# A change to a kernel

A Trainium2 kernel in raw Bass. Each change is traced through the code before it is run; then its result is given, and at the end why.

## The inputs

From the reference program:

~~~python
D_MODEL = 1024
BATCH = 1
SEQ = 512
DEPTH = 1
GRID_W = 64
CTX_LEN = 256
HEAD_DIM = 64
ATTN_Q_HEADS = 8
ATTN_KV_HEADS = 2
ATTN_GROUP = ATTN_Q_HEADS // ATTN_KV_HEADS
WINDOW = 128
ATTN_BLOCK = 128
ROPE_BASE = 10000.0
DN_HEADS = 8
DN_HEAD_DIM = 64
CONV_W = 3
CHUNK = 64
N_DIR = 2
D_FF = 4 * D_MODEL
EPS = 1e-6
NEG_INF = -1e30
ATTN_WIDTH = ATTN_Q_HEADS * HEAD_DIM
KV_WIDTH = ATTN_KV_HEADS * HEAD_DIM
DN_WIDTH = DN_HEADS * DN_HEAD_DIM
IN_SPLITS = (ATTN_WIDTH, KV_WIDTH, KV_WIDTH, DN_WIDTH, DN_WIDTH, DN_WIDTH, DN_WIDTH,
             N_DIR * DN_HEADS, N_DIR * DN_HEADS, D_MODEL, D_MODEL)
IN_WIDTH = 4 * DN_WIDTH + ATTN_WIDTH + 2 * KV_WIDTH + 2 * N_DIR * DN_HEADS + 2 * D_MODEL
DEPTH_2 = 2
POOL_WIDTH = 512
POOL_WINDOWS = (2, 4, 8, 16)
POOL_GROUPS = len(POOL_WINDOWS)
POOL_GC = POOL_WIDTH // POOL_GROUPS
N_HEADS = 4
V_DIM = 2 * HEAD_DIM
QK_WIDTH = N_HEADS * 2 * HEAD_DIM
ATTN_WIDTH_2 = N_HEADS * V_DIM
MIX_WIDTH = POOL_WIDTH + ATTN_WIDTH_2
def setup_inputs(seed=0):
    out = dict(first_inputs(seed))
    for name, value in second_inputs(seed + 1).items():
        if name != "x":
            out[name + "_2"] = value
    return out
def setup_inputs(seed=0):
    import zlib
    import numpy as np
    out = dict(_drawn_inputs(seed))
    spreads = {}
    factors = {'ctx': 3.89,
     'g_norm1': 2.672,
     'q_norm_g': 8.0,
     'k_norm_g': 8.0,
     'attn_sink': 8.0,
     'dn_norm_g': 5.29,
     'g_mix_2': 7.854,
     'g_mlp_2': 4.124,
     'lam_q2_2': 5.594,
     'g_subln_2': 22.165}
    for name, (base, spread) in spreads.items():
        noise = np.random.default_rng([zlib.crc32(name.encode()), seed]).standard_normal(out[name].shape)
        drawn = base * np.exp(spread * noise) if base else spread * noise
        out[name] = __import__('jax').numpy.asarray(drawn.astype(out[name].dtype))
    for name, factor in factors.items():
        out[name] = (out[name] * factor).astype(out[name].dtype)
    return out
~~~

## The kernel

This version passes the check below. Parts that the changes do not touch are left out, as marked.

~~~python
from contextlib import ExitStack
from itertools import cycle
import numpy as np
import concourse.bass as bass
from concourse import mybir
F32 = mybir.dt.float32
F32R = mybir.dt.float32r
BF16 = mybir.dt.bfloat16
ALU = mybir.AluOpType
ACT = mybir.ActivationFunctionType
AXX = mybir.AxisListType.X
P = 128
KT = 8
T = 512
TC = 256
# ... lines 16 to 37 left out
class Sig:
# ... lines 39 to 44 left out
    def also(self, name):
        self.at[name] = self.n
# ... lines 47 to 53 left out
class Banks:
# ... lines 55 to 59 left out
    def take(self, name, among=None, width=1):
        among = list(among or self.use)
        b = among[self.n % len(among)]
        self.n += 1
        old = {self.tenant[x] for x in range(b, b + width)} - {None}
        for x in range(b, b + width):
            self.tenant[x] = name
        self.at[name] = b
        return [s[o] for o in sorted(old, key=str) for s in self.by if o in s.at]
# ... lines 69 to 73 left out
def build(nc, I, out):
    ctx = ExitStack()
    with ctx:
# ... lines 77 to 81 left out
        acc = sig("tensor_done")
# ... lines 83 to 85 left out
        come = {n: sig(f"in_{n}") for n in ("par1", "ident", "x", "cx", "cst", "par2", "cs1", "cst2", "cx2", "rope", "wpl",
# ... lines 87 to 93 left out
        xT = sb("xT", [P, KT, T])
# ... lines 95 to 99 left out
        ones = sb("ones", [P, P])
        rs = sb("rs", [P, T])
        sq = sb("sq", [P, 2, T])
        mi = sb("mi", [P, 16])
        REST = 18432
        def region(names):
            st = ExitStack()
# ... lines 107 to 116 left out
        ps = Banks(psum, (act, dve))
# ... lines 118 to 128 left out
        def Q2(name, layer):
            a, w = po2[name]
            return par2[:, layer, a:a + w]
# ... lines 132 to 135 left out
        def of(tile, at=0, sl=slice(None)):
            return lambda k: pair(tile, at + k, sl)
# ... lines 138 to 232 left out
        final = {x[0]: n for n, x in enumerate(pieces)}
# ... lines 234 to 236 left out
        def sync_loads(e):
            for name, k, src, w, before in loads:
                if before in final:
                    e.wait_ge(*lo[final[before]])
# ... lines 241 to 277 left out
        def pe_tile(e, n, groups, kt=KT, middle=None):
            lhs = pe_piece(e, n)
            for i, (name, rhs, w, ready) in enumerate(groups):
                for t in ps.take(name):
                    e.wait_ge(*t)
                product(e, ps[name][:, 0:w], lhs, rhs, kt, name, ready, middle if i == len(groups) - 1 else None)
            acc.also(("used", n))
# ... lines 285 to 308 left out
        def act_silu_c(e, tag, c, u, waits):
# ... lines 310 to 314 left out
            e.activation(u, u, ACT.Exp, scale=-1.0).then_inc(*act())
# ... lines 316 to 345 left out
        def pe_ada_t(e, i):
            e.wait_ge(*act["ada", i])
            if i == 0:
                e.wait_ge(*come["ident"]["in"])
# ... lines 350 to 360 left out
        def dve_ada(e, i):
# ... lines 362 to 367 left out
            e.tensor_tensor(o, o, bias.rearrange("p (m o) -> p m o", o=1).to_broadcast([P, 4, 2]), ALU.add).then_inc(
                *dve(("mod", i)))
        def dve_gain(e, o, m, part_, j, g):
            e.scalar_tensor_tensor(o, m[:, part_ * 8:part_ * 8 + 8, j], 1.0, g, ALU.add, ALU.mult).then_inc(*dve())
        def act_square(e, tag, k, x, bufs):
            if k > 1:
                e.wait_ge(*dve[tag, "sum", k - 1])
            e.activation(bufs[min(k, 1)], x, ACT.Square).then_inc(*act((tag, "sq", k)))
        def dve_square_sum(e, tag, k, bufs):
            e.wait_ge(*act[tag, "sq", k])
            if k > 1:
                e.wait_ge(*dve[tag, "sum", k - 1])
            e.tensor_tensor(bufs[0], bufs[0], bufs[1], ALU.add).then_inc(*dve((tag, "sum", k)))
        def pe_stat(e, tag, n, bufs, among=None):
            for t in ps.take((tag, "st"), among):
                e.wait_ge(*t)
            e.wait_ge(*dve[tag, "sum", KT - 2])
            e.matmul(ps[tag, "st"][:, 0:n], ones[:, :], bufs[0], start=True, stop=False)
            e.wait_ge(*act[tag, "sq", KT - 1])
            e.matmul(ps[tag, "st"][:, 0:n], ones[:, :], bufs[1], start=False, stop=True).then_inc(*acc((tag, "st")))
        def act_root(e, name, o, src, scale):
            e.activation(o, src, ACT.Ln, scale=scale, bias=eps[0:o.shape[0], :]).then_inc(*act(name))
            e.wait_ge(*act.prev())
            e.activation(o, o, ACT.Exp, scale=-0.5).then_inc(*act((name, "root")))
        def act_rms(e, tag, n, o):
            e.wait_ge(*acc[tag, "st"])
            act_root(e, (tag, "st"), o, ps[tag, "st"][:, 0:n], 1.0 / 1024)
            act.also((tag, "rs"))
# ... lines 396 to 399 left out
        def act_norm(e, tag, bv, dst, bufs, ks=range(KT)):
            for k in ks:
                e.wait_ge(*dve[tag, "y", k])
                e.activation(dst[:, 0, k, :], bufs[k % 4], ACT.Identity, bias=bv(k)).then_inc(*act((tag, "hi", k)))
# ... lines 404 to 406 left out
        def dve_norm_steps(e, tag, x, r, av, bv, dst, bufs, stats=None):
            e.wait_ge(*act[stats or tag, "rs"])
            e.wait_ge(*dve.prev())
            for k in range(KT + 2):
# ... lines 411 to 416 left out
                if k >= 2:
                    e.wait_ge(*act[tag, "hi", k - 2])
                    e.scalar_tensor_tensor(dst[:, 1, k - 2, :], bufs[(k - 2) % 4], bv(k - 2),
                                           dst[:, 0, k - 2, :].bitcast(F32), ALU.add, ALU.subtract).then_inc(
                        *dve((tag, k - 2)))
        def act_head(e, name, dst, src, s, square, waits=()):
# ... lines 423 to 430 left out
            e.activation(s, src, ACT.Square).then_inc(*act(name))
# ... lines 432 to 439 left out
        def dve_head_scale(e, name, dst, g, r):
            e.wait_ge(*act[(name, "bd"), "root"])
            e.scalar_tensor_tensor(dst, dst, g, r, ALU.mult, ALU.mult).then_inc(*dve((name, "scaled")))
# ... lines 443 to 447 left out
        def dve_head_turn(e, name, n, dst, tables, r):
# ... lines 449 to 453 left out
            e.tensor_tensor(dst, dst, r, ALU.add).then_inc(*dve((name, "end")))
# ... lines 455 to 469 left out
        def pool_start(e):
            e.dma_start(par1[:, :], I["par1"]).then_inc(*come["par1"]("in", 16))
            e.dma_start(C("ident"), I["consts"][:, 0:128]).then_inc(*come["ident"]("in", 16))
            e.dma_start(xT[:, :, :], I["xT"]).then_inc(*come["x"]("in", 16))
            e.memset(ones[:, :], 1.0).then_inc(*pool("ones"))
# ... lines 475 to 477 left out
            e.dma_start(cx, I["ctxT"]).then_inc(*come["cx"]("in", 16))
            e.wait_ge(*raw_in[load_slot["ada", 3]]["ada", 3])
            e.dma_start(cst[:, 128:CW], I["consts"][:, 128:CW]).then_inc(*come["cst"]("in", 16))
            e.dma_start(cs1, I["rope1"]).then_inc(*come["cs1"]("in", 16))
            e.dma_start(par2[:, :, :], I["par2"]).then_inc(*come["par2"]("in", 16))
            e.wait_ge(*come["cx"]["in"])
            for k in range(KT):
                if k > 3:
                    e.wait_ge(*acc["c1", "st", k - 4])
# ... lines 487 to 489 left out
        def act_first_squares(e, ks):
            for k in ks:
                if k > 3:
                    e.wait_ge(*acc["x1", "st", k - 4])
                e.activation(bufs_x[k % 4], xT[:, k, :], ACT.Square).then_inc(*act(("x1", "sq", k)))
        def pe_first_sums(e, tag, sig_, ks):
            n, bufs = first_squares[tag]
            for k in ks:
# ... lines 498 to 500 left out
                e.wait_ge(*sig_[tag, "sq", k])
                e.matmul(ps[tag, "st"][:, 0:n], ones[:, :], bufs[k % 4], start=k == 0, stop=k == KT - 1).then_inc(
                    *acc((tag, "st", k)))
            acc.also((tag, "st"))
        def tensor_in(e):
# ... lines 506 to 508 left out
            e.wait_ge(*pool["ones"])
# ... lines 510 to 516 left out
        def scalar_in(e):
# ... lines 518 to 521 left out
            e.wait_ge(*come["x"]["in"])
# ... lines 523 to 538 left out
        def vector_in(e):
# ... lines 540 to 559 left out
            e.wait_ge(*come["cst"]["in"])
# ... lines 561 to 594 left out
        def tensor_qkv(e):
# ... lines 596 to 610 left out
            for m in range(4):
                pe_tile(e, 3 + m, [(("q", m), of(hh), T, None)])
                if m == 0:
                    pe_v_turn(e)
                    e.wait_ge(*come["cst"]["in"])
                    pe_head_sum(e, "k", T, sq[:, 0, :])
                    pe_head_sum(e, "kc", TC, s_kc)
                if m == 1:
                    e.wait_ge(*come["cs1"]["in"])
# ... lines 620 to 633 left out
        def act_conv(e, n, m, j, k, dst):
# ... lines 635 to 637 left out
            e.activation(dst, ps[n, m, k][:, 0:dst.shape[1]], ACT.Identity, scale=w[:, 12 + j:13 + j]).then_inc(
                *act(("conv", n, m, k)))
        def dve_conv(e, n, m, j, k, dst):
            w, src, c = Q("convw"), ps[n, m, k], dst.shape[1]
            e.wait_ge(*act["conv", n, m, k])
            e.scalar_tensor_tensor(dst[:, 1:c], src[:, 0:c - 1], w[:, j:j + 1], dst[:, 1:c], ALU.mult,
                                   ALU.add).then_inc(*dve())
            e.wait_ge(*dve.prev())
            e.scalar_tensor_tensor(dst[:, 0:c - 1], src[:, 1:c], w[:, 24 + j:25 + j], dst[:, 0:c - 1], ALU.mult,
                                   ALU.add).then_inc(*dve((n, m, k)))
# ... lines 648 to 650 left out
        def scalar_qkv(e):
# ... lines 652 to 660 left out
            for i, (name, x, n) in enumerate(ab_x):
                e.wait_ge(*acc[name])
                e.activation(x, ps[name][0:48, 0:n], ACT.Identity, bias=Q("dtb")[0:48, :]).then_inc(*act(name))
# ... lines 664 to 666 left out
                e.activation(ab_s[i], ab_s[i], ACT.Exp, scale=-1.0).then_inc(*act())
# ... lines 668 to 694 left out
        def vector_qkv(e):
# ... lines 696 to 701 left out
            for i, (name, x, n) in enumerate(ab_x):
# ... lines 703 to 706 left out
                e.scalar_tensor_tensor(x[0:32, :], x[0:32, :], 0.0, s[0:32, :], ALU.max, ALU.add).then_inc(
# ... lines 708 to 733 left out
        def meet(e, own, stage):
            own.also(("end", stage))
            for s in (acc, act, dve, pool):
                if s is not own or s is not acc:
                    e.wait_ge(*s["end", stage])
# ... lines 739 to 783 left out
        def pe_attention_scores(e, i):
# ... lines 785 to 787 left out
            e.wait_ge(*dve[("q", t4), "end"])
# ... lines 789 to 880 left out
        def act_silu(e, f):
# ... lines 882 to 885 left out
            else:
                e.wait_ge(*dve[("q", 3), "end"])
            e.activation(sg[f % 2][:, 0:dst.shape[1]], dst, ACT.Tanh).then_inc(*act(("silu", f)))
        def dve_silu(e, f):
            n, m, _, g, dst = flow(f)
            e.wait_ge(*act["silu", f])
            e.scalar_tensor_tensor(dst, sg[f % 2][:, 0:dst.shape[1]], 1.0, dst, ALU.add, ALU.mult).then_inc(
# ... lines 893 to 921 left out
        def dve_attention_weights(e, i):
# ... lines 923 to 925 left out
            e.tensor_tensor(su, su, es, ALU.add).then_inc(*dve())
# ... lines 927 to 930 left out
        def dve_masks(e):
            e.wait_ge(*lo[final[load_before["att"]]])
# ... lines 933 to 1002 left out
        def vector_gates(e):
            e.wait_ge(*acc["gate"])
            e.wait_ge(*dve[("q", 3), "end"])
            e.tensor_copy(rs[:, 0:192], ps_gate()).then_inc(*dve("gate"))
# ... lines 1007 to 1083 left out
        def dve_unit_scale(e, i):
            n, _, _, _, x = flow(unit[i])
            e.wait_ge(*act[("l2", i), "root"])
# ... lines 1087 to 1247 left out
        def pe_gate_tile(e, m, middle=None):
# ... lines 1249 to 1306 left out
        def vector_delta(e):
# ... lines 1308 to 1311 left out
            e.wait_ge(*(lo[final[before]] if before in final else acc[before]))
# ... lines 1313 to 1323 left out
        def dve_step(e, s, step):
            A, V, Xt, IT = tA[s % 2], tV[s % 2], tXt[s % 3], tIT[s % 3]
            latent = s >= 4
            if step == "differences":
# ... lines 1328 to 1330 left out
                e.tensor_tensor(by_way(A), by_way(sD), masks("mstrict"), ALU.add).then_inc(*dve(("E", s)))
# ... lines 1332 to 1377 left out
            elif step == "d":
                if s < LAST:
                    e.wait_ge(*acc["d", s])
                    e.wait_ge(*dve["Sg", s])
                    e.tensor_tensor(sS, sS, head8(("d", s)), ALU.add).then_inc(*dve(("d", s)))
                    dve.also(("S", s))
                if latent:
                    e.wait_ge(*acc["io", s])
                    e.tensor_tensor(sT2, sT2, head8(("io", s)), ALU.add).then_inc(*dve(("io", s)))
# ... lines 1387 to 1418 left out
        def gpsimd_delta(e):
            before = load_before["scr"]
            e.wait_ge(*(lo[final[before]] if before in final else acc[before]))
            e.memset(heads(sS), 0.0).then_inc(*pool("S"))
            for step, s in events:
# ... lines 1424 to 1438 left out
                elif step == "d" and s >= 4:
                    e.wait_ge(*dve["io", s])
                    for d in range(2):
# ... lines 1442 to 1444 left out
                        else:
                            e.wait_ge(*pool["o", 15 - s])
                            e.tensor_tensor(o, o, half(sT2, d), ALU.add).then_inc(*pool(("o", s)))
                elif step == "z5" and s == LAST:
                    e.wait_ge(*acc["scr2"])
                    e.dma_start(cb1, I["c1"]).then_inc(*come["cb"]("c1", 16))
# ... lines 1451 to 1455 left out
            e.dma_start(cst[:, CW - CW2:CW], I["consts2"]).then_inc(*come["cst2"]("in", 16))
# ... lines 1457 to 1471 left out
        def tensor_merge(e):
# ... lines 1473 to 1475 left out
            for r in range(4):
                for t in ps.take(("yd", r)):
                    e.wait_ge(*t)
                e.wait_ge(*dve["of"])
# ... lines 1480 to 1498 left out
        def scalar_merge(e):
# ... lines 1500 to 1515 left out
            for mt in range(8):
# ... lines 1517 to 1520 left out
                e.activation(sq[:, 0, :], ps["ga", mt], ACT.Sigmoid).then_inc(*act(("ga", mt)))
                e.wait_ge(*acc["gd", mt])
                e.activation(sq[:, 1, :], ps["gd", mt], ACT.Sigmoid).then_inc(*act(("gd", mt)))
                e.wait_ge(*dve["u", mt])
                e.activation(yy[:, 0, mt, :], sq[:, 0, :], ACT.Copy).then_inc(*act(("yy", mt)))
            table(e, SET_EXP_LN)
        def vector_merge(e):
# ... lines 1528 to 1533 left out
            e.wait_ge(*act["of", "root"])
            e.tensor_tensor(of_o, of_o, ssum.rearrange("p (x o) -> p x o", o=1).to_broadcast([P, 32, 64]),
                            ALU.mult).then_inc(*dve("of"))
# ... lines 1537 to 1553 left out
            for mt in range(8):
# ... lines 1555 to 1561 left out
                e.tensor_tensor(sq[:, 0, :], sq[:, 0, :], ps["ba", mt], ALU.mult).then_inc(*dve(("ba", mt)))
# ... lines 1563 to 1565 left out
                e.tensor_tensor(sq[:, 1, :], sq[:, 1, :], ps["bd", mt], ALU.mult).then_inc(*dve(("bd", mt)))
                e.wait_ge(*dve.prev())
                e.tensor_tensor(sq[:, 0, :], sq[:, 0, :], sq[:, 1, :], ALU.add).then_inc(*dve(("u", mt)))
                e.wait_ge(*act["yy", mt])
                e.tensor_tensor(yy[:, 1, mt, :], sq[:, 0, :], yy[:, 0, mt, :].bitcast(F32), ALU.subtract).then_inc(
# ... lines 1571 to 1575 left out
        SQX = [sq[:, i, :] for i in range(2)]
        SQC = [rs[:, 0:TC], rs[:, TC:T]]
        def dve_residual(e, name, x, mt, w, gain):
            e.wait_ge(*acc[name])
            e.scalar_tensor_tensor(x[:, mt, 0:w], ps[name][:, 0:w], gain, x[:, mt, 0:w], ALU.mult, ALU.add).then_inc(
# ... lines 1581 to 1584 left out
        def gate_col(md, part_, mt, j):
            return md[:, part_ * 8 + mt, j:j + 1]
# ... lines 1587 to 1598 left out
        def vector_out1(e):
            e.wait_ge(*dve["ada1"])
            for m in range(8):
                split_lo(e, first["out0"] + m + 2)
                dve_residual(e, ("out", m), xT, m, T, gate_col(mod, 2, m, 0))
                if 0 < m < KT - 1:
                    dve_square_sum(e, "x2", m, SQX)
        def modulation(l, at, n, at_weights, share):
# ... lines 1607 to 1613 left out
            def gpsimd(e):
                e.dma_start(cb, I["c2"]).then_inc(*come["cb"](l, 16))
# ... lines 1616 to 1620 left out
            def scalar(e):
                for i, _ in enumerate(act_silu_c(e, tag, cb, u, [come["cb"][l]])):
# ... lines 1623 to 1625 left out
            def vector(e):
                silu = dve_silu_c(e, tag, cb, u, cb, [come["cb"][l]])
                todo = list(enumerate(jobs))
                for half in range(128):
# ... lines 1630 to 1632 left out
                    for i, (t, j) in todo[:n_ops]:
                        e.wait_ge(*wada_in[t % n][l, t])
                        e.wait_ge(*dve["modulated", l, jobs[i - 1]] if i else dve[tag])
                        e.tensor_tensor_reduce(junk, w[t % n], cb[:, j * 1024:j * 1024 + 1024], 1.0,
                                               Q2("bada", l)[:, t:t + 1], ALU.mult, ALU.add,
                                               mods[:, 1 + l, t, j:j + 1]).then_inc(*dve(("modulated", l, (t, j))))
                        if i == len(jobs) - 1:
                            dve.also(("mods", l))
                            if l:
                                dve.also("ada_slot")
# ... lines 1643 to 1645 left out
                assert not todo
            return gpsimd, scalar, vector
        def dve_gains2(e, l):
            md = mods[:, 1 + l, :, :]
            e.wait_ge(*dve["mods", l])
            dve_gain(e, A1, md, 1, 0, Q2("gmix", l))
            dve_gain(e, A1c, md, 1, 1, Q2("gmix", l))
# ... lines 1653 to 1659 stand in the diff
            def tensor(e, ready):
                beside = aside[3](e) if aside and len(aside) > 3 else iter(())
                for j, h, hid, x, w, bufs, bank in by_size:
                    n = start("u", 0)
                    pe_tiles(e, [n, n + 1], [(tag, "u", 0, m, j) for m in range(2)], of(h), w, by_feature, ready[j])
                for m in range(2):
                    acc.also(("used", start("u", 0) + m))
                for q in range(4):
                    for m in range(8):
                        next(beside, None)
                        if m + 8 * q < 2:
                            continue
                        pe_tile(e, start("u", q) + m, [((tag, "u", q, m, j), of(h), w, None)
                                                       for j, h, hid, x, w, bufs, bank in rows_])
# ... lines 1674 to 1679 stand in the diff
                                middle=(lambda: pe_row_stat(e, (tag, "s"), rows_[1])) if end and len(rows_) > 1 else None)
                        if q == 2 and m == 7:
                            ps.use = range(8 - len(rows_))
                pe_row_stat(e, (tag, "s"), rows_[0])
            def scalar(e, norm):
                e.wait_ge(*dve[norm, KT - 1])
                beside = aside[1](e) if aside else iter(())
                for q in range(4):
                    for m in range(8):
                        split_hi(e, start("u", q) + m + 2)
                        for j, h, hid, x, w, bufs, bank in rows_:
                            r = sq[:, (m + j) % 2, 0:w]
                            e.wait_ge(*acc[tag, "u", q, m, j])
                            i = (8 * q + m) * len(rows_) + j
                            if i > 1:
                                e.wait_ge(*dve[tag, "r", i - 1])
                            e.activation(r, ps[tag, "u", q, m, j][:, 0:w], ACT.Relu).then_inc(
                                *act((tag, "u", q, m, j)))
                            e.wait_ge(*dve[tag, "r2", i])
                            e.activation(hid[:, 0, m, :], r, ACT.Copy).then_inc(*act((tag, "hid", q, j, m)))
# ... lines 1700 to 1706 stand in the diff
                        next(beside, None)
            def vector(e):
                beside = aside[2](e) if aside else iter(())
                for q in range(4):
                    for m in range(8):
                        split_lo(e, start("u", q) + m + 2)
                        for row in rows_:
                            j, h, hid, x, w, bufs, bank = row
                            r = sq[:, (m + j) % 2, 0:w]
                            i = (8 * q + m) * len(rows_) + j
                            e.wait_ge(*act[tag, "u", q, m, j])
                            e.tensor_tensor(r, r, r, ALU.mult).then_inc(*dve((tag, "r2", i)))
                            if row is rows_[0]:
                                next(beside, None)
                            e.wait_ge(*act[tag, "hid", q, j, m])
                            e.tensor_tensor(hid[:, 1, m, :], r, hid[:, 0, m, :].bitcast(F32), ALU.subtract).then_inc(
                                *dve(((tag, "hid", q, j), m)))
                            dve.also((tag, "r", i))
                        next(beside, None)
# ... lines 1726 to 1731 stand in the diff
                            dve_residual(e, (tag, "d", q, m, j), x, m, w, gate_col(md, 5, m, j))
# ... lines 1733 to 1739 stand in the diff
        mod_l0 = modulation(0, ar[:, 9216:13312], 3, ar[:, 13312:16384],
                            lambda n: (0, 0) if n >= 56 else (0, 2) if n // 8 % 2 else (1, 1))
        mod_l1 = modulation(1, ada_slot, 1, ada_slot[:, 3072:4096], lambda n: (0, 2 if n < 24 else 1 if n < 56 else 0))
        rs_c2 = ar[:, 8192:8448]
        bufs_c2 = [ar2[:, 11264 + 256 * i:11520 + 256 * i] for i in range(4)]
        CS, CN = ("c2", "s"), ("c2", "n")
# ... lines 1746 to 1749 left out
        def tensor_beside0(e):
# ... lines 1751 to 1753 left out
            for t in ps.take("lam"):
                e.wait_ge(*t)
            e.wait_ge(*dve["lam"])
            e.matmul(ps["lam"][:, 0:4], ones[:, :], lam, start=True, stop=True).then_inc(*acc("lam"))
        def scalar_beside0(e):
# ... lines 1759 to 1761 left out
            e.wait_ge(*come["cx2"]["in"])
            for k in range(KT):
                act_square(e, CS, k, ctx2[:, k, :], SQC)
# ... lines 1765 to 1767 left out
            act_rms(e, CS, TC, rs_c2)
# ... lines 1769 to 1776 left out
        def vector_beside0(e):
            norm = dve_norm_steps(e, CN, ctx2, rs_c2, lambda k: col(A1c, k), shift_c2, hc2, bufs_c2, CS)
            for half, _ in enumerate(mod_l0[2](e)):
# ... lines 1780 to 1785 left out
                if n == 15:
                    for l in range(2):
                        lv_ = Q2("lam", l).rearrange("p (i q) -> p i q", i=2)
                        e.tensor_tensor(lam[:, l, :], lv_[:, :, 0], lv_[:, :, 1], ALU.mult).then_inc(*dve("lam"))
                        e.tensor_scalar(gs2[:, l:l + 1], Q2("gsub", l), 1.0 - lam_init[l], None, ALU.mult).then_inc(
                            *dve(("gs", l)))
                if n == 24:
# ... lines 1793 to 1795 left out
                    for l in range(2):
                        e.tensor_scalar(nlam2[:, l, :], nlam2[:, l, :], -lam_init[l], None, ALU.add).then_inc(
# ... lines 1798 to 1803 left out
        mlp0 = mlp_streams("m0", mod, [(0, hh, gg, xT, T, SQX, 7)], beside0)
        def gpsimd_mlp0(e):
            e.wait_ge(*acc["out", 7])
            e.dma_start(ctx2[:, :, :], I["ctxT2"]).then_inc(*come["cx2"]("in", 16))
# ... lines 1808 to 1811 left out
        def scalar_mlp0(e):
            act_rms(e, "x2", T, rs[:, :])
            act_norm(e, "x2", shift2(mod, 0), hh, bufs_2)
            mlp0[1](e, "x2")
        def vector_mlp0(e):
            dve_norm(e, "x2", xT, rs[:, :], gain2, shift2(mod, 0), hh, bufs_2)
            mlp0[2](e)
        def second(l):
            last = l == 1
            md = mods[:, 1 + l, :, :]
# ... lines 1822 to 1838 left out
            shift = lambda j: lambda k: md[:, k, j:j + 1]
            both_streams = lambda name, m: [((l, name, m, j), of((hh, hc2)[j]), (T, TC)[j], None)
                                            for j in streams_of(name)]
            jobs = [(kind, qb, t4) for t4 in range(4) for kind in range(1 if last else 2) for qb in range(2 if kind else 4)]
            nj = len(jobs)
            e_buf = [soft[:, i * 768:(i + 1) * 768] for i in range(2)]
            e_second = soft[:, 1536:2304]
            p_t = soft[:, 2304:3072].rearrange("p (j q) -> p j q", j=6)
            streams_of = lambda name: range(2 if name == "k" or not last else 1)
            flows = [(name, m, j) for name, m in (("k", 2), ("q", 2), ("k", 3), ("q", 3), ("u", 2), ("u", 1), ("u", 0))
                     for j in streams_of(name)]
# ... lines 1850 to 1856 stand in the diff
                    act_rms(e, cs, TC, rsc2)
                    act_norm(e, tc, shift(1), hc2, bufs_c2, range(0, 3))
                act_rms(e, xs, T, rs[:, :])
                if l:
                    act_norm(e, tc, shift(1), hc2, bufs_c2, range(3, KT))
                act_norm(e, tx, shift(0), hh, bufs_x2)
            def vector_head(e):
# ... lines 1864 to 1866 left out
                dve_norm(e, tx, xT, rs[:, :], lambda k: col(A1, k), shift(0), hh, bufs_x2, xs)
            def gpsimd_head(e):
                e.wait_ge(*dve["mods", l])
                e.wait_ge(*acc[xs, "st"])
                e.dma_start(rope, I["rope2"]).then_inc(*come["rope"](l, 16))
                e.dma_start(wpl, I["w_pool"][l]).then_inc(*come["wpl"](l, 16))
# ... lines 1873 to 1878 left out
            def pe_turn(e, name, m):
                if (name, m) == ("k", 0):
                    e.wait_ge(*come["cst2"]["in"])
                pe_head_turn(e, (l, name, m, 0), T, rope_dst(name, m), "perm2", act[l, name, m, 0])
            def tensor_in2(e):
                ps.use = range(8)
                n = tile_piece[l, "u", 3]
                cn = [(i, (l, name, m, 1)) for i, (name, m) in enumerate((("u", 3), ("k", 0), ("q", 0)))
                      if name == "k" or not last]
                pe_tiles(e, [n + i for i, _ in cn], [name for _, name in cn], of(hc2), TC,
                         [(i, k) for k in range(KT) for i in range(len(cn))], tc)
                pe_tiles(e, [n, n + 1], [(l, "u", 3, 0), (l, "k", 0, 0)], of(hh), T, by_feature, tx)
                for i in range(2):
                    acc.also(("used", n + i))
                pe_tiles(e, [n + 2], [(l, "q", 0, 0)], of(hh), T, [(0, k) for k in range(KT)], tx)
                acc.also(("used", n + 2))
                pe_turn(e, "k", 0)
                n = first[f"in{l}v"]
                for kh in range(4):
# ... lines 1898 to 1900 left out
                    for i in range(6):
                        if kh == 0:
                            for t in ps.take((l, "v", i)):
# ... lines 1904 to 1919 left out
                e.wait_ge(*come["wpl"][l])
# ... lines 1921 to 1931 left out
            def act_keep(e, name, m, j):
                e.wait_ge(*acc[l, name, m, j])
                e.activation(ctx_dst(name, m) if j else rope_dst(name, m), ps[l, name, m, j][:, 0:(T, TC)[j]],
                             ACT.Identity, scale=0.125 if name == "q" else 1.0).then_inc(*act((l, name, m, j)))
# ... lines 1936 to 1970 left out
            def gpsimd_in2(e):
                e.wait_ge(*lo[final[load_before[f"mix{l}"]]])
# ... lines 1973 to 1975 left out
            def dve_pool_sums(e, m, j):
# ... lines 1977 to 1980 left out
                elif j:
                    e.wait_ge(*lo[final[load_before[f"att{l}"]]])
                else:
                    e.wait_ge(*act[tc, "hi", KT - 1])
                for i in range(m + 1):
# ... lines 1986 to 1989 left out
                    e.tensor_tensor(two[:, 0:L], cur[:, 0:L], cur[:, 1 << i:(1 << i) + L], ALU.add).then_inc(
# ... lines 1991 to 2007 left out
            def dve_turn_sin(e, name, m):
                e.wait_ge(*acc[(l, name, m, 0), "pm"])
                e.wait_ge(*dve.prev())
                e.tensor_tensor(rs[:, :], ps[(l, name, m, 0), "pm"], rope[:, 1, :], ALU.mult).then_inc(
                    *dve(((l, name, m, 0), "pm")))
            def dve_turn_cos(e, name, m):
# ... lines 2014 to 2016 left out
                e.tensor_tensor(x, x, rs[:, :], ALU.add).then_inc(*dve(((l, name, m, 0), "end")))
            def vector_in2(e):
                n = tile_piece[l, "u", 3]
                split_lo(e, n + 4)
                e.wait_ge(*come["rope"][l])
# ... lines 2022 to 2038 left out
            def steps2():
# ... lines 2040 to 2072 left out
                            put("split", n + 1, tile_piece[l, name, m] + 3)
# ... lines 2074 to 2086 left out
                end = max(n for n, mine in enumerate(steps) if mine)
# ... lines 2088 to 2158 left out
            def pe_product2(e, what, a, b):
# ... lines 2160 to 2169 left out
                else:
# ... lines 2171 to 2176 left out
                    e.matmul(o, ones[:, :], diagonal(b), start=False, stop=True).then_inc(*acc((l, "n2", a, b)))
# ... lines 2178 to 2194 left out
            def tensor_attention2(e):
                for i in range(6):
                    e.wait_ge(*act[l, "v", i])
                e.wait_ge(*dve[(l, "q", 0, 0), "end"])
                for i, parts, at in steps2():
                    if i + 1 < nj:
                        kind, qb, t4 = jobs[i + 1]
                        for name in "kq":
                            e.wait_ge(*dve[(l, name, t4, 0), "end"])
# ... lines 2204 to 2232 left out
            def act_soft2(e, i, p):
                n = cols_of(i)
                nm0, su0, nm1, su1, _, _ = small2(i)
                e.wait_ge(*dve[l, "m2", i, p])
# ... lines 2237 to 2257 left out
            def act_head_square(e, t4, kind):
# ... lines 2259 to 2261 left out
                e.activation(squares[kind], head_out2(t4, kind), ACT.Square).then_inc(*act((l, "osq", t4, kind)))
            def act_head_root2(e, t4, kind):
                e.wait_ge(*acc[l, "n2", t4, kind])
                e.activation(squares[kind], ps[l, "n2", t4, kind][:, 0:(T, TC)[kind]], ACT.Ln,
                             scale=1.0 / 128).then_inc(*act((l, "n2", t4, kind)))
                e.wait_ge(*act.prev())
                e.activation(squares[kind], squares[kind], ACT.Exp, scale=-0.5).then_inc(*act((l, "root2", t4, kind)))
# ... lines 2269 to 2277 left out
            def scalar_attention2(e):
                e.wait_ge(*lo[final[load_before[f"att{l}"]]])
# ... lines 2280 to 2307 left out
            def dve_weights2(e, i):
# ... lines 2309 to 2319 left out
                e.scalar_tensor_tensor(e0, e1, ratio, e0, ALU.mult, ALU.add).then_inc(*dve((l, "w2", i)))
# ... lines 2321 to 2362 left out
            def tensor_out2(e):
                pe_out_tiles(e, [(1, k) for k in OK[0:6]] + [(i, k) for k in OK[6:8] for i in range(2)])
                n = first[f"o{l}0"]
                for m in range(2):
                    if not last:
                        pe_tiles(e, [n + m], [(l, "out", m, 1)], of(hc2), TC, [(0, k) for k in range(KT)], (l, "mixlo", 1))
                    acc.also(("used", n + m))
                for m in range(2, 8):
                    end = m == 7 and not last
                    pe_tile(e, n + m, [((l, "out", m, j), of(h), w, None)
                                       for j, h, hid, x, w, bufs, bank in out_rows[::-1 if end else 1]],
                            middle=(lambda: pe_row_stat(e, (l, "so"), out_rows[1])) if end else None)
                pe_row_stat(e, (l, "so"), out_rows[0])
            def scalar_out2(e):
                split_hi(e, first[f"o{l}0"] + 1)
                meet(e, act, (l, "attention"))
                for m in range(8):
                    split_hi(e, first[f"o{l}0"] + m + 2)
                    for j, h, hid, x, w, bufs, bank in out_rows[::-1 if m == 7 else 1]:
                        e.wait_ge(*dve[l, "out", m, j])
                        act_square(e, (l, "so", j), m, x[:, m, 0:w], bufs)
            def vector_out2(e):
                split_lo(e, first[f"o{l}0"] + 1)
                meet(e, dve, (l, "attention"))
                for m in range(8):
                    split_lo(e, first[f"o{l}0"] + m + 2)
                    for j, h, hid, x, w, bufs, bank in out_rows[::-1 if m == 7 else 1]:
                        dve_residual(e, (l, "out", m, j), x, m, w, gate_col(md, 2, m, j))
# ... lines 2391 to 2393 left out
            r_out = rs[:, :], rsc2
            def tensor_mlp(e):
                ps.use = range(8)
                up_down[0](e, [(l, "mx", 0), (l, "mx", 1)])
            def scalar_mlp(e):
                norm_c = lambda ks: act_norm(e, (l, "mx", 1), shift2(md, 1), hc2, bufs_m[1], ks)
                if not last:
                    act_rms(e, (l, "so", 1), TC, rsc2)
                    norm_c(range(0, 3))
                act_rms(e, (l, "so", 0), T, rs[:, :])
                if not last:
                    norm_c(range(3, KT))
                act_norm(e, (l, "mx", 0), shift2(md, 0), hh, bufs_m[0])
                up_down[1](e, (l, "mx", 0))
            def vector_mlp(e):
                for j, h, hid, x, w, bufs, bank in out_rows[::-1]:
                    dve_norm(e, (l, "mx", j), x, r_out[j], gains[j], shift2(md, j), h, bufs_m[j], (l, "so", j))
                up_down[2](e)
            def gpsimd_mlp(e):
                meet(e, pool, (l, "attention"))
                if l == 0:
                    e.wait_ge(*acc[load_before["ada_slot"]])
                    mod_l1[0](e)
            return ([tensor_in2, tensor_attention2, tensor_out2, tensor_mlp],
                    [scalar_head, scalar_in2, scalar_attention2, scalar_out2, scalar_mlp],
# ... lines 2419 to 2435 stand in the diff
                stage(e)
            tensor_mlp0(e)
            acc.also("mlp0")
            for stages in second_block:
                for stage in stages[0]:
                    stage(e)
        def scalar_program(e):
            for stage in (scalar_in, scalar_qkv, scalar_attention, scalar_unit, scalar_delta,
                          scalar_merge, scalar_out1):
                stage(e)
            scalar_mlp0(e)
            act.also("mlp0")
# ... lines 2448 to 2454 stand in the diff
                stage(e)
            vector_mlp0(e)
            dve.also("mlp0")
            for stages in second_block:
# ... lines 2459 to 2465 stand in the diff
            gpsimd_delta(e)
            gpsimd_mlp0(e)
# ... lines 2468 to 2473 stand in the diff
        def restart():
            for s in sigs:
                s.n = 0
            done["hi"] = done["lo"] = 0
            ps.restart()
        dry = Counting()
        for program in (tensor_program, scalar_program, vector_program, gpsimd_program, sync_program):
# ... lines 2481 to 2613 left out
~~~

## The check

Each version is built for the chip and then run in the instruction-level simulator with its race detector on. The run must end, and the outputs must be finite and agree with the reference within bounds. A version can fail by a data race, a semaphore race, a deadlock, NaN or inf, wrong values, a read of memory that it has not written, or a refusal by the build. The simulator fills memory that was never written with NaN and refuses most reads of bytes that still belong to an earlier tile.

## Change 1, to the kernel above

~~~diff
--- before.py
+++ after.py
@@ -1653,7 +1653,8 @@
             dve_gain(e, A2, md, 4, 0, Q2("gmlp", l))
             if l == 0:
                 dve_gain(e, A2c, md, 4, 1, Q2("gmlp", l))
-        def mlp_streams(tag, md, rows_, aside=None):
+        TOKENS = (slice(0, TC), slice(TC, T))
+        def mlp_streams(tag, md, rows_, aside=None, final=False):
             def start(way, q):
                 return first[f"{tag}{way}{2 * q}"]
             by_size = rows_[::-1]
@@ -1674,6 +1675,12 @@
                     for m in range(8):
                         next(beside, None)
                         end = q == 3 and m == 7
+                        if end and final:
+                            hid = rows_[0][2]
+                            pe_tile(e, start("d", q) + m, [((tag, "d", q, m, t), of(hid, 0, TOKENS[t]), TC, None)
+                                                           for t in range(2)], middle=lambda: pe_end_stat(e, 0))
+                            pe_end_stat(e, 1)
+                            return
                         pe_tile(e, start("d", q) + m,
                                 [((tag, "d", q, m, j), of(hid), w, (tag, "hid", q, j) if m == 0 else None)
                                  for j, h, hid, x, w, bufs, bank in (by_size if end else rows_)],
@@ -1700,7 +1707,9 @@
                         next(beside, None)
                     for m in range(8):
                         split_hi(e, start("d", q) + m + 2)
-                        if q == 3:
+                        if final and q == 3:
+                            act_end(e, m, split=m == 7)
+                        elif q == 3:
                             for j, h, hid, x, w, bufs, bank in (by_size if m == 7 else rows_):
                                 e.wait_ge(*dve[tag, "d", q, m, j])
                                 act_square(e, (tag, "s", j), m, x[:, m, 0:w], bufs)
@@ -1726,6 +1735,9 @@
                     for m in range(8):
                         split_lo(e, start("d", q) + m + 2)
                         next(beside, None)
+                        if final and q == 3 and m == 7:
+                            dve_end_residual(e)
+                            return
                         for j, h, hid, x, w, bufs, bank in (by_size if q == 3 and m == 7 else rows_):
                             if q:
                                 e.wait_ge(*dve[tag, "d", q - 1, m, j])
@@ -1733,7 +1745,40 @@
                             if q == 3 and 0 < m < KT - 1:
                                 dve_square_sum(e, (tag, "s", j), m, bufs)
                         next(beside, None)
+            def pe_end_stat(e, t):
+                for x in ps.take((tag, "st", t), (7,) if t == 0 else None):
+                    e.wait_ge(*x)
+                o, (total, square) = ps[tag, "st", t][:, 0:TC], SQX
+                e.wait_ge(*dve[(tag, "s", 0), "sum", KT - 2])
+                e.matmul(o, ones[:, :], total[:, TOKENS[t]], start=True, stop=False)
+                e.wait_ge(*act[tag, "sq7", t])
+                e.matmul(o, ones[:, :], square[:, TOKENS[t]], start=False, stop=True).then_inc(*acc((tag, "st", t)))
+            def act_end(e, m, split):
+                if not split:
+                    e.wait_ge(*dve[tag, "d", 3, m, 0])
+                    act_square(e, (tag, "s", 0), m, xT[:, m, :], SQX)
+                    if m == KT - 2:
+                        e.wait_ge(*act[(tag, "s", 0), "sq", m])
+                        for k in range(KT - 1):
+                            e.activation(xT[:, k, :], xT[:, k, :], ACT.Identity, scale=gfin(k)).then_inc(
+                                *act((tag, "gained", k)))
+                    return
+                for t in range(2):
+                    e.wait_ge(*dve[tag, "d", 3, m, t])
+                    if t == 0:
+                        e.wait_ge(*dve[(tag, "s", 0), "sum", KT - 2])
+                    e.activation(SQX[1][:, TOKENS[t]], xT[:, m, TOKENS[t]], ACT.Square).then_inc(*act((tag, "sq7", t)))
+                    e.wait_ge(*acc[tag, "st", t])
+                    act_root(e, (tag, "st", t), rs[:, TOKENS[t]], ps[tag, "st", t][:, 0:TC], 1.0 / 1024)
+            def dve_end_residual(e):
+                for t in range(2):
+                    e.wait_ge(*dve[tag, "d", 2, 7, 0])
+                    e.wait_ge(*acc[tag, "d", 3, 7, t])
+                    x = xT[:, 7, TOKENS[t]]
+                    e.scalar_tensor_tensor(x, ps[tag, "d", 3, 7, t][:, 0:TC], gate_col(md, 5, 7, 0), x, ALU.mult,
+                                           ALU.add).then_inc(*dve((tag, "d", 3, 7, t)))
             return tensor, scalar, vector
+        gfin = lambda k: Q2("gfin", 0)[:, k:k + 1]
         gain2 = lambda k: col(A2, k)
         shift2 = lambda md, j: lambda k: md[:, 24 + k, j:j + 1]
         bufs_2 = mod_bufs(T, ar[:, 8192:9216])
@@ -1850,7 +1895,7 @@
             out_rows = [(0, hh, None, xT, T, SQX, 7)] + ([] if last else [(1, hc2, None, ctx2, TC, SQC, 6)])
             bufs_m = mod_bufs(T, ar2[:, 9216:10240]), [ar2[:, 256 * i:256 * i + 256] for i in range(4)]
             rows_ = [(0, hh, g2, xT, T, SQX, 7)] + ([] if last else [(1, hc2, gc2, ctx2, TC, SQC, 6)])
-            up_down = mlp_streams(f"m{l + 1}", md, rows_, None if last else mod_l1)
+            up_down = mlp_streams(f"m{l + 1}", md, rows_, None if last else mod_l1, last)
             def scalar_head(e):
                 split_hi(e, tile_piece[l, "u", 3] + 2)
                 if l:
@@ -2419,17 +2464,31 @@
                     [vector_head, vector_in2, vector_attention2, vector_out2, vector_mlp],
                     [gpsimd_head, gpsimd_in2, gpsimd_mlp])
         second_block = [second(0), second(1)]
-        def scalar_final(e):
-            act_rms(e, ("m2", "s", 0), T, rs[:, :])
+        def scaled(t, k0, k1):
+            x = xT[:, k0:k1, TOKENS[t]]
+            return x, rs[:, TOKENS[t]].rearrange("p (o n) -> p o n", o=1).to_broadcast([P, k1 - k0, TC])
         def vector_final(e):
-            e.wait_ge(*act[("m2", "s", 0), "rs"])
-            for k in range(KT):
-                e.scalar_tensor_tensor(xT[:, k, :], xT[:, k, :], Q2("gfin", 0)[:, k:k + 1], rs[:, :], ALU.mult,
-                                       ALU.mult).then_inc(*dve("out"))
+            e.wait_ge(*act["m2", "gained", 6])
+            for t in range(2):
+                e.wait_ge(*act[("m2", "st", t), "root"])
+                x, r = scaled(t, 3, 7)
+                e.tensor_tensor(x, x, r, ALU.mult).then_inc(*dve(("scaled", t, 0)))
+                x = xT[:, 7, TOKENS[t]]
+                e.wait_ge(*dve["m2", "d", 3, 7, t])
+                e.scalar_tensor_tensor(x, x, gfin(7), rs[:, TOKENS[t]], ALU.mult, ALU.mult).then_inc(*dve(("scaled", t)))
+        def gpsimd_final(e):
+            e.wait_ge(*act["m2", "gained", 2])
+            for t in range(2):
+                e.wait_ge(*act[("m2", "st", t), "root"])
+                x, r = scaled(t, 0, 3)
+                e.tensor_tensor(x, x, r, ALU.mult).then_inc(*pool(("scaled", t)))
         def sync_out(e):
-            e.wait_ge(*dve["end"])
-            e.dma_start(out, xT[:, :, :]).then_inc(*come["out"]("out", 16))
-            e.wait_ge(*come["out"]["out"])
+            for t in range(2):
+                e.wait_ge(*dve["scaled", t])
+                e.dma_start(out[:, 3:8, TOKENS[t]], xT[:, 3:8, TOKENS[t]]).then_inc(*come["out"](("vector", t), 16))
+                e.wait_ge(*pool["scaled", t])
+                e.dma_start(out[:, 0:3, TOKENS[t]], xT[:, 0:3, TOKENS[t]]).then_inc(*come["out"](("gpsimd", t), 16))
+            e.wait_ge(*come["out"]["gpsimd", 1])
         def tensor_program(e):
             for stage in (tensor_in, tensor_qkv, tensor_attention, tensor_unit, tensor_delta,
                           tensor_merge, tensor_out1):
@@ -2448,7 +2507,6 @@
             for stages in second_block:
                 for stage in stages[1]:
                     stage(e)
-            scalar_final(e)
         def vector_program(e):
             for stage in (vector_in, vector_qkv, vector_attention, vector_unit, vector_delta,
                           vector_merge, vector_out1):
@@ -2459,7 +2517,6 @@
                 for stage in stages[2]:
                     stage(e)
             vector_final(e)
-            dve.also("end")
         def gpsimd_program(e):
             pool_start(e)
             meet(e, pool, "unit")
@@ -2468,6 +2525,7 @@
             for stages in second_block:
                 for stage in stages[3]:
                     stage(e)
+            gpsimd_final(e)
         def sync_program(e):
             sync_loads(e)
             sync_out(e)
~~~

### Trace

1. Hunks in order.
 - `TOKENS` and a `final=False` parameter on `mlp_streams`: two column halves, 0:256 and 256:512.
 - Tensor side: the last down tile (q=3, m=7) becomes two 256-column groups, with `pe_end_stat(e, 0)` as `middle`, then `pe_end_stat(e, 1)` and `return`.
 - Scalar side: `act_end` replaces the squares at q=3.
 - Vector side: `dve_end_residual` at q=3, m=7, then `return`.
 - New helpers touch, among others, bank 7 plus one rotating bank for the statistics, the two banks of the last down tile, `sq` (as `SQX`), `rs` and `xT`, and signals acc, act and dve. `gfin` is a new lambda.
 - `up_down` passes `last`.
 - `scalar_final` goes; `vector_final`, the new `gpsimd_final` and `sync_out` divide `xT` by k and by half.
 - `dve.also("end")` goes, and `gpsimd_final(e)` is called.

2. Names. Does the parameter `final` hide the dict `final = {x[0]: n ...}` where it is needed? The body of `mlp_streams` prints in full across listing and diff, and no `final[` occurs in it; `split_lo` and `split_hi` are defined outside. `gfin` is assigned in `build` after the nested defs but before any program runs, so the closure resolves. `pe_end_stat` is defined after `tensor`, but before `tensor` is called. For l=1 the tag is `f"m{l + 1}"` = "m2", matching the literals in `vector_final`. The `m0` call and l=0 keep `final` false, so they run the old path.

3. PE, last tile. `rows_` for l=1 has one row, with `hid = rows_[0][2]` = g2. `of(hid, 0, TOKENS[t])` has the signature `of(tile, at=0, sl=...)`, so group t streams columns of half t, width 256, into names ("m2","d",3,7,t). Ready is None, as the old m=7 group had. `ps.use` became range(7) after q=2, m=7. Let the take counter be n at group 0: banks n%7 and (n+1)%7. The middle takes `(7,)`, giving bank 7 and counter n+3. Stat 1 then takes (n+3)%7. All four differ. The old tenant of stat 1's bank is the take at n-4, tile d,3,3, and `take` returns its dve signal as a wait. Bank 7's tenant predates the narrowing to seven banks (an earlier u or d tile), and its reader's signal is likewise returned. No bank is overwritten under a reader.

4. Does the middle create a cycle? Stat 0 waits for `dve[("m2","s",0),"sum",6]` and `act["m2","sq7",0]`. That Square waits for `dve["m2","d",3,7,0]`, which waits for `acc["m2","d",3,7,0]`, produced by group 0, issued entirely before the middle. The vector loop reaches m=7 after `dve_square_sum` for m=6, which needs act sq 6 and DVE's own sum 5. After sq7 half 0, ACT waits for `acc["m2","st",0]`, issued from the middle, before group 1 ends. Then DVE's t=1 residual waits for group 1, which depends on nothing later than stat 0. ACT's t=1 Square waits for that residual, and stat 1 waits for the Square. The chain is linear. The exact k at which `product` calls `middle` is left out, but any k gives the same chain.

5. The acc counter. Stat 0 increments before group 1's final increment. The PE completes matmuls in program order, so a count belongs to one matmul; `acc.at` is counted by running the program dry in the same order. `acc.also(("used", n))` comes after group 1, which is only later. The removed `pe_row_stat` increment had one listed consumer, the `act_rms` in `scalar_final`, which is also removed.

6. Buffers for the sums. ACT's sq7 half 0 overwrites SQX[1] columns 0:256; the DVE sum for k=6 reads SQX[1]. `if t == 0: e.wait_ge(*dve[(tag, "s", 0), "sum", KT - 2])` closes that for both halves, since ACT is in order. Stat 0 reads SQX[1] half 0 while ACT may write half 1: disjoint. SQX[0] is final after sum 6. Both stat matmuls cover 256 columns with `start` then `stop` in their own bank, so no other group's bits are cleared: the Trainium skill's PSUM page says a first matmul clears bits for its whole bank, and each stat bank has one open group.

7. In-place gain. At m=6, ACT squares xT[6], waits for `act[(tag, "s", 0), "sq", m]`, then writes `xT[:, k, :]` for k 0..6. Does anyone still use those rows? DVE residuals for k ≤ 6 are finished: ACT waited for `dve[tag, "d", 3, 6, 0]`, later in the dve count than the others. ACT's own squares of k ≤ 6 finished before the sq 6 count. The DVE sums read only `SQX`. So the statistic is over unscaled values and the gain is applied once; row 7 gets `gfin(7)` in `vector_final`. The scale operand `gfin(k)` is a [P,1] SBUF slice of `par2`; the same kind stands in `scale=w[:, 12 + j:13 + j]`. `par2` landed before DVE's `Q2` work, upon which ACT has long waited.

8. DVE m=7. The residual for t reads PSUM d,3,7,t and one SBUF tensor: one PSUM tensor input, legal. Its write to xT[7] follows `dve[tag, "d", 2, 7, 0]`, so the same-engine read-after-write is covered. Skipping the tail after `return` loses only `next(beside, None)`, and `beside` is empty for l=1.

9. Roots. `act_root(e, (tag,"st",t), rs half t, ...)` signals `(("m2","st",t),"root")`, exactly the key that `act[("m2", "st", t), "root"]` forms. Ln writes rs half t, then `act.prev()`, then Exp. Earlier readers of `rs` (the norm of xT on DVE) precede everything DVE signalled at q=3. DVE and Pool read half 0 while ACT writes half 1: disjoint columns.

10. Final scaling. DVE takes k 3..6 through `scaled(t, 3, 7)` after gained 6; Pool takes k 0..2 after gained 2, and the root wait lies later in the act count anyway. xT[7] half t: ACT's Square read it before `acc st t`, which precedes the root; the DVE residual is waited for explicitly. Regions of DVE and Pool never meet. Pool touches only SBUF: `rs` broadcast over k and `xT`, fp32, no PSUM, so the operands are legal. Result: x·gfin·rs for all eight k.

11. Output. Could the shared semaphore `come["out"]` be met early? Four DMAs add 16 each, the first three are never waited on alone, and `come["out"]["gpsimd", 1]` is 64, reached only when all have landed. The DMA page's caution about two transfers sharing one semaphore concerns intermediate thresholds; there are none here. Each DMA waits for the producer of its rows: `dve["scaled", t]` comes after the k 3..6 multiply in the dve count, and `pool["scaled", t]` covers rows 0..2. DVE results for t=1 touch other columns. Slices 3:8 and 0:3 by two halves cover `out` once. `dve["end"]` had its only printed reader in the old `sync_out`.

12. Weighing. No fault found. The riskiest access is ACT's in-place gain on xT[0..6] beside the other engines, closed by `e.wait_ge(*dve[tag, "d", 3, m, 0])` with the sq 6 wait, and by the `gained` waits of its readers. Remaining doubt lies in left-out lines: `product`, `split_hi` and `Sig`. The forecast is a pass.

Verdict before the run: it passes the check (chance of passing: 85 in 100).

### Result

The version passed the check. It also gave the right result on a Trainium2 chip.

## Why change 1 passed

A near version deadlocked:

~~~text
DeadlockException: Deadlock detected!
simulate(): machine quiescent with 11 timeline(s) still parked — deadlock:
  Core 0: DVE waits for ACT, ACT waits for DVE.
  Core 0: DVE is stuck at I-19296 (TensorTensor, kernel.py:260): piece_hi (Sem100) is 50 and must be >= 51. ACT I-23540 (Activation, kernel.py:253) would add 1, but comes 2 instructions after I-23537, where ACT is stuck; 244 more instructions would add to it.
  Core 0: ACT is stuck at I-23537 (Activation, kernel.py:375): vector_done (Sem104) is 708 and must be >= 1912. DVE I-19298 (TensorScalarPtr, kernel.py:1580) would add 1, but comes 1 instruction after I-19296, where DVE is stuck; 1205 more instructions would add to it.
[cut]
~~~

From that version to this one:

~~~diff
--- before.py
+++ after.py
@@ -2473,8 +2473,8 @@
                 e.wait_ge(*act[("m2", "st", t), "root"])
                 x, r = scaled(t, 3, 7)
-                e.tensor_tensor(x, x, r, ALU.mult).then_inc(*dve(("out", t, 0)))
+                e.tensor_tensor(x, x, r, ALU.mult).then_inc(*dve(("scaled", t, 0)))
                 x = xT[:, 7, TOKENS[t]]
                 e.wait_ge(*dve["m2", "d", 3, 7, t])
-                e.scalar_tensor_tensor(x, x, gfin(7), rs[:, TOKENS[t]], ALU.mult, ALU.mult).then_inc(*dve(("out", t)))
+                e.scalar_tensor_tensor(x, x, gfin(7), rs[:, TOKENS[t]], ALU.mult, ALU.mult).then_inc(*dve(("scaled", t)))
         def gpsimd_final(e):
             e.wait_ge(*act["m2", "gained", 2])
@@ -2482,10 +2482,10 @@
                 e.wait_ge(*act[("m2", "st", t), "root"])
                 x, r = scaled(t, 0, 3)
-                e.tensor_tensor(x, x, r, ALU.mult).then_inc(*pool(("out", t)))
+                e.tensor_tensor(x, x, r, ALU.mult).then_inc(*pool(("scaled", t)))
         def sync_out(e):
             for t in range(2):
-                e.wait_ge(*dve["out", t])
+                e.wait_ge(*dve["scaled", t])
                 e.dma_start(out[:, 3:8, TOKENS[t]], xT[:, 3:8, TOKENS[t]]).then_inc(*come["out"](("vector", t), 16))
-                e.wait_ge(*pool["out", t])
+                e.wait_ge(*pool["scaled", t])
                 e.dma_start(out[:, 0:3, TOKENS[t]], xT[:, 0:3, TOKENS[t]]).then_inc(*come["out"](("gpsimd", t), 16))
             e.wait_ge(*come["out"]["gpsimd", 1])
~~~

The easiest place to break was the names of the new signals. `dve_residual(e, ("out", m), xT, m, T, ...)` in `vector_out1` signals DVE under its name argument, as `e.wait_ge(*dve[l, "out", m, j])` shows for the second block. A name holds one count, `self.at[name] = self.n`, filled in by a dry pass, and of a signal `restart` resets only `s.n`, so a later use of a name replaces the earlier count.

The near version signalled its last multiplies as `dve(("out", t))`, giving ("out", 0) and ("out", 1) a second meaning. Its message fits exactly. DVE stands at 708, with I-19298 and 1205 more increments still to come, so the program ends at 1914. The last four DVE increments belong to `vector_final`; the second of them, ("out", 0), is 1912. That is the value ACT demands at I-23537, an `act_square` by its line 375, likely the first one of `scalar_out1`, whose lines are left out. DVE waits in turn for `piece_hi` 51, which ACT would raise two instructions later.

`dve(("scaled", t))` avoids this: no printed DVE signal has that key, since `(name, "scaled")` puts the word second. The Pool rename plays no part in the message. The rule comes from the code.

The trace in hindsight. The forecast was right, but the deciding point was not tested: steps 2, 9 and 11 match keys to their waiters and never ask whether another signal already bears `("scaled", t)`. Step 4's wait chain covers only the tail, whereas the near version locked much earlier.
Step 6 is false where it says "while ACT may write half 1": ACT waits for `acc[tag, "st", t]` with t = 0 before the second Square, so stat 0 has finished by then.
Step 12 names the in-place gain as riskiest; the near run shows the signal names were.
Step 11's 64 and step 3's n-4, tile d,3,3, recount correctly. The run settles the doubts left on `product`, `split_hi` and `Sig`.

To carry over. When a change adds named signals to a shared counter whose names are filled in by a dry pass, check each new key against every key already recorded on that counter, because a reused key moves the earlier waits to the later count.
